# A change to a kernel

A Trainium2 kernel in raw Bass. Each change is traced through the code before it is run; then its result is given, and at the end why.

## The inputs

From the reference program:

~~~python
D_MODEL = 1024
BATCH = 1
SEQ = 512
DEPTH = 1
D_MIX = D_MODEL
D_HGRN = D_MIX // 2
N_HGRN_HEADS = 4
HGRN_HEAD_DIM = D_HGRN // N_HGRN_HEADS
D_CONV = D_MIX - D_HGRN
N_CONV_GROUPS = 8
CONV_WIDTH = 31
D_FF = 2816
CHUNK = 64
ALPHA = (2.0 * DEPTH) ** 0.25
BETA = (8.0 * DEPTH) ** -0.25
LN_EPS = 1e-5
RMS_EPS = 1e-6
D_IN = 4 * D_HGRN + 2 * D_CONV
_first_inputs = first_inputs
_narrow_inputs = first_inputs
D_MIX_2 = D_MODEL
GM_HEADS = 8
GM_WIDTH = D_MIX_2 // 2
GM_HEAD_DIM = GM_WIDTH // GM_HEADS
GM_CHUNK = 128
DN_HEADS = 4
DN_WIDTH = D_MIX_2 - GM_WIDTH
DN_HEAD_DIM = DN_WIDTH // DN_HEADS
DN_CHUNK = 64
CONV_K = 4
COL_GM = 0
COL_Q = COL_GM + 2 * GM_WIDTH
COL_K = COL_Q + DN_WIDTH
COL_V = COL_K + DN_WIDTH
COL_Z = COL_V + DN_WIDTH
COL_A = COL_Z + DN_WIDTH
COL_B = COL_A + DN_HEADS
D_IN_2 = COL_B + DN_HEADS
PEER_HEADS = 8
N_KEYS = 128
N_EXPERTS = N_KEYS * N_KEYS
PEER_QUERY_DIM = 256
PEER_HALF = PEER_QUERY_DIM // 2
PEER_TOPK = 16
PEER_BLOCK = 128
def setup_inputs(seed=0):
    out = dict(first_inputs(seed))
    for name, value in second_inputs(seed + 1).items():
        if name != "x":
            out[name + "_2"] = value
    for name, value in third_inputs(seed + 2).items():
        if name != "x":
            out[name + "_3"] = value
    return out
def setup_inputs(seed=0):
    import zlib
    import numpy as np
    out = dict(_drawn_inputs(seed))
    spreads = {}
    factors = {'norm1_w_2': 3.101,
     'meta_tokens_3': 3.191,
     'norm1_w_3': 8.0,
     'ret_norm_w_3': 6.246,
     'conv_b_3': 54.947,
     'dt_bias_3': 7.789,
     'a_log_3': 8.0,
     'd_skip_3': 39.491,
     'ssd_norm_w_3': 35.536,
     'norm2_w_3': 14.357,
     'norm2_w_2': 4.016,
     'peer_u_2': 2.917}
    for name, (base, spread) in spreads.items():
        noise = np.random.default_rng([zlib.crc32(name.encode()), seed]).standard_normal(out[name].shape)
        drawn = base * np.exp(spread * noise) if base else spread * noise
        out[name] = jnp.asarray(drawn.astype(out[name].dtype))
    for name, factor in factors.items():
        out[name] = (out[name] * factor).astype(out[name].dtype)
    return out
~~~

## The kernel

This version passes the check below. Parts that the changes do not touch are left out, as marked.

~~~python
import math
from contextlib import ExitStack
import concourse.bass as bass
from concourse import mybir
F32 = mybir.dt.float32
F32R = mybir.dt.float32r
BF16 = mybir.dt.bfloat16
I32 = mybir.dt.int32
U32 = mybir.dt.uint32
ACT = mybir.ActivationFunctionType
ALU = mybir.AluOpType
AX = mybir.AxisListType
P = 128
LINE, HOME = 512, 160
RING = 4
D = 1024
DB = D // P
T = 512
NC = T // P
FF1 = 2816
ALPHA = 2.0 ** 0.25
BETA_LN_EPS = 1e-5
RMS_EPS = 1e-6
class Program:
    def __init__(self, nc, dram):
        self.nc, self.dram, self.n, self.used, self.at = nc, dram, 0, [], 0
    def sems(self, ctx, *names):
        self.n += 1
        new = [self.nc.alloc_semaphore(f"{name}_{self.n}") for name in names]
        self.used += new
        return new
# ... lines 32 to 35 left out
    def sb(self, ctx, name, shape, dt=F32):
        self.n += 1
        before = self.at
        ctx.callback(self.back, before)
        self.at = before + (4 * math.prod(shape[1:]) + 31) // 32 * 32
        return ctx.enter_context(self.nc.sbuf_tensor(f"{name}_{self.n}", shape, dt))
# ... lines 42 to 46 left out
    def sb_right(self, ctx, name, shape, dt=F32):
# ... lines 48 to 54 left out
class Parts:
    def __init__(self, p, ctx, name, shape, lined=True):
        if lined:
            p.lined(ctx)
        self.hi = p.sb(ctx, name + "_hi", shape, F32R)
        self.lo = p.sb(ctx, name + "_lo", shape, F32R)
    def rest(self, nc, at, value):
        return nc.vector.tensor_tensor(self.lo[at], value, self.hi[at].bitcast(F32), ALU.subtract)
    def products(self, other):
        return (self.hi, other.hi), (self.hi, other.lo), (self.lo, other.hi)
class Later(Parts):
    def __init__(self, p, name, shape):
        self.p, self.name, self.shape = p, name, shape
    def place(self, ctx):
        Parts.__init__(self, self.p, ctx, self.name, self.shape)
        return self
class Rows(Parts):
    def __init__(self, parts):
        self.hi = parts.hi[:].rearrange("p u (k e) -> p u k e", k=DB)
        self.lo = parts.lo[:].rearrange("p u (k e) -> p u k e", k=DB)
class Section(Parts):
    def __init__(self, parts, a, b):
        self.hi, self.lo = parts.hi[:, a:b, :], parts.lo[:, a:b, :]
class Tally:
    def __init__(self, p, squares, slot=0):
        self.p, self.squares, self.total, self.scratch = p, squares, p.tally[:, slot, :], p.tally[:, 1 - slot, :]
        self.updated, self.added = p.sems(None, "updated", "added")
        if squares:
            (self.squared,) = p.sems(None, "squared")
        p.nc.gpsimd.memset(self.total, 0.0).then_inc(self.added, 1)
    def take(self, dve, x, n):
        nc = self.p.nc
        dve.wait_ge(self.updated, n + 1)
        dve.wait_ge(self.added, n + 1)
        if self.squares:
            nc.vector.tensor_tensor(self.scratch, at_block(x, n), at_block(x, n), ALU.mult).then_inc(self.squared, 1)
            dve.wait_ge(self.squared, n + 1)
# ... lines 92 to 97 stand in the diff
        self.hi_ready, self.lo_ready = p.sems(ctx, "hi_ready", "lo_ready")
    def tensor(self, pe):
        pass
    def scalar(self, act):
        for k in range(self.kb):
            if self.arrived is not None:
                act.wait_ge(self.arrived[k], 16)
            self.p.nc.scalar.activation(self.parts.hi[:, k, :], self.src[:, k, :], ACT.Copy).then_inc(self.hi_ready, 1)
    def vector(self, dve, first_weights=None, second_weights=None):
        if first_weights is not None:
            first_weights()
            second_weights()
        for k in range(self.kb):
            dve.wait_ge(self.hi_ready, k + 1)
            self.parts.rest(self.p.nc, (slice(None), k, slice(None)), self.src[:, k, :]).then_inc(self.lo_ready, 1)
class RootSplit:
    def __init__(self, p, ctx, src, parts, kb, gain, tally, rstd):
        self.p, self.src, self.parts, self.kb, self.gain, self.tally, self.rstd = p, src, parts, kb, gain, tally, rstd
        self.eps_col = p.sb(ctx, "eps_col", [P, 2])
        self.sums = p.ps(ctx, "sums", [P, 512])
        self.hi_ready, self.lo_ready, self.eps_set, self.summed, self.rooted, self.rstd_ready = p.sems(
            ctx, "hi_ready", "lo_ready", "eps_set", "summed", "rooted", "rstd_ready")
    def tensor(self, pe):
        self.p.nc.tensor.matmul(self.sums[:], self.p.ones, self.tally.total, start=True, stop=True).then_inc(self.summed, 1)
    def scalar(self, act):
        nc = self.p.nc
        for k in range(self.kb):
            nc.scalar.activation(self.parts.hi[:, k, :], self.src[:, k, :], ACT.Copy, scale=self.gain[:, k:k + 1]) \
                .then_inc(self.hi_ready, 1)
            if k == 0:
                act.wait_ge(self.eps_set, 1)
# ... lines 129 to 145 left out
class Norm:
    def __init__(self, p, ctx, src, dst, kb, width, eps, gain, bias=None, center=True, func=ACT.Identity,
                 parts=None, first=0, after=None, squares=None, rstd=None, root_in_bank=False, tally=None, lo_ready=None, lo_from=0, sums=None):
        self.p, self.src, self.kb, self.width, self.eps = p, src, kb, width, eps
        self.gain, self.bias, self.center, self.func = gain, bias, center, func
        self.parts, self.first, self.after = parts, first, after
        self.tally, self.lo_from = tally, lo_from
# ... lines 153 to 155 left out
        self.sq = p.sb(ctx, "squares", [P, 4, width])[:] if squares is None else squares
        self.slots = self.sq.shape[1]
        self.dst = dst
        self.eps_col = p.sb(ctx, "eps_col", [P, 2])
        self.sums = p.ps(ctx, "sums", [P, 2 if center else 1, halves, 512])[:] if sums is None else sums
# ... lines 161 to 163 left out
            self.rstd = p.sb(ctx, "rstd", [P, width])[:] if rstd is None else rstd
        self.eps_set, self.rms_ready, self.rstd_ready, self.scaled, self.sq_used = p.sems(
            ctx, "eps_set", "rms_ready", "rstd_ready", "scaled", "sq_used")
# ... lines 167 to 169 left out
            self.mean_ready, self.centered = p.sems(ctx, "mean_ready", "centered")
        if bias is not None:
            (self.done,) = p.sems(ctx, "done")
        if parts is not None:
            (self.hi_ready,) = p.sems(ctx, "hi_ready")
            (self.lo_ready,) = p.sems(ctx, "lo_ready") if lo_ready is None else (lo_ready,)
    def out(self, k):
        return self.dst[:, k, :] if self.dst is not None else self.sq[:, k % self.slots, :]
    def halved(self, ap):
        return ap if len(self.spans) == 1 else ap.rearrange("p (a t) -> p a t", a=2)
    def total(self, s):
        n = self.spans[0][1]
        return self.sums[:, s, 0, 0:n] if len(self.spans) == 1 else self.sums[:, s, :, 0:n]
# ... lines 183 to 185 left out
    def tensor(self, pe):
        nc, kb = self.p.nc, self.kb
        if self.center and self.tally is not None:
            nc.tensor.matmul(self.total(0), self.p.ones, self.tally.total, start=True, stop=True).then_inc(self.mean_ready, 1)
        elif self.center:
# ... lines 191 to 195 left out
            last.then_inc(self.mean_ready, 1)
        if self.sums_of == 1:
            nc.tensor.matmul(self.total(0), self.p.ones, self.tally.total, start=True, stop=True).then_inc(self.sq_used, 1)
            return
        for k in range(kb):
            pe.wait_ge(self.sq_ready, k + 1)
            for j, (c, n) in enumerate(self.spans):
                last = nc.tensor.matmul(self.sums[:, 1 if self.center else 0, j, 0:n], self.p.ones,
                                        self.sq[:, k % self.slots, c:c + n], start=(k == 0), stop=(k == kb - 1))
            last.then_inc(self.sq_used, 1)
    def scalar(self, act):
        nc, kb, center = self.p.nc, self.kb, self.center
        act.wait_ge(self.eps_set, 1)
        nc.scalar.activation(self.eps_col[:, 1:2], self.eps_col[:, 0:1], ACT.Sqrt)
        for k in range(kb if self.sums_of == kb else 0):
            if center:
                act.wait_ge(self.centered, k + 1)
            else:
                self.source_ready(act, k)
            if k >= self.slots:
                act.wait_ge(self.sq_used, k - self.slots + 1)
            nc.scalar.activation(self.sq[:, k % self.slots, :], (self.dst if center else self.src)[:, k, :], ACT.Square) \
                .then_inc(self.sq_ready, 1)
# ... lines 219 to 225 stand in the diff
            if self.parts is not None:
                if self.bias is not None:
                    act.wait_ge(self.done, k + 1)
                nc.scalar.activation(self.parts.hi[:, k, self.first:self.first + self.width], self.out(k), ACT.Copy) \
                    .then_inc(self.hi_ready, 1)
    def vector(self, dve, first_weights=None, second_weights=None):
        nc, kb = self.p.nc, self.kb
        lag = 3 if self.dst is not None else min(2, self.slots - 1)
        nc.vector.memset(self.eps_col[:, 0:1], self.eps).then_inc(self.eps_set, 1)
        if self.center:
            dve.wait_ge(self.mean_ready, 1)
            for k in range(kb):
                nc.vector.scalar_tensor_tensor(out=self.halved(self.dst[:, k, :]), in0=self.total(0), scalar=-1.0 / (kb * P),
                                               in1=self.halved(self.src[:, k, :]), op0=ALU.mult, op1=ALU.add) \
                    .then_inc(self.centered, 1)
        if first_weights is not None and self.sums_of == kb:
            first_weights()
            second_weights()
        dve.wait_ge(self.rms_ready, 1)
        nc.vector.reciprocal(self.rstd, self.rstd).then_inc(self.rstd_ready, 1)
        if first_weights is not None and self.sums_of == 1:
            first_weights()
        dve.wait_ge(self.rstd_ready, 1)
        x = self.dst if self.center else self.src
        for k in range(kb + lag):
            if k < kb:
                if self.dst is None and k >= self.slots:
                    dve.wait_ge(self.lo_ready, self.lo_from + k - self.slots + 1)
                nc.vector.scalar_tensor_tensor(out=self.out(k), in0=x[:, k, :], scalar=self.gain[:, k:k + 1],
                                               in1=self.rstd, op0=ALU.mult, op1=ALU.mult).then_inc(self.scaled, 1)
            if self.parts is not None and k >= lag:
                dve.wait_ge(self.hi_ready, k - lag + 1)
                self.parts.rest(nc, (slice(None), k - lag, slice(self.first, self.first + self.width)), self.out(k - lag)) \
                    .then_inc(self.lo_ready, 1)
# ... lines 260 to 265 stand in the diff
        self.squares, self.sums = squares, sums
        self.both = p.sb(ctx, "both_gains", [P, DB])
        self.scale = p.sb(ctx, "scale", [P, 2, T])
        self.eps = p.sb(ctx, "eps", [P, 2])
        self.warm = p.sb(ctx, "warm", [P, 1])
        self.gain2 = gain2
        self.prepared, self.sq_ready, self.paired, self.summed, self.merged, self.rooted, self.inverted, self.scaled, \
            self.hi_ready, self.lo_ready, self.renewed = p.sems(
                ctx, "prepared", "sq_ready", "paired", "summed", "merged", "rooted", "inverted", "scaled", "hi_ready",
                "lo_ready", "renewed")
    def tensor(self, pe):
        for m in range(DB):
            pe.wait_ge(self.paired, m + 1)
            last = self.p.nc.tensor.matmul(self.sums[:, m % 2, :], self.p.ones, self.squares[:, 2 * m, :],
                                           start=(m < 2), stop=(m >= DB - 2))
        last.then_inc(self.summed, 1)
    def scalar(self, act):
        nc = self.p.nc
        for n in range(2 * DB):
            k = 2 * (n // 4) + n % 2
            gain = self.gain1[:, k:k + 1] if n % 4 >= 2 else 1.0
            nc.scalar.activation(self.squares[:, n, :], self.x[:, k, :], ACT.Square, scale=gain).then_inc(self.sq_ready, 1)
# ... lines 288 to 294 left out
        for k in range(DB):
            act.wait_ge(self.scaled, k + 1)
# ... lines 297 to 338 left out
class Placed:
    def __init__(self, p, ctx, src, dst, width):
        self.p, self.src, self.dst, self.width = p, src, dst, width
        self.hi_placed, self.lo_placed = p.sems(ctx, "hi_placed", "lo_placed")
    def tensor(self, pe):
        pass
    def scalar(self, act):
        nc, n = self.p.nc, self.width
        nc.scalar.activation(self.dst.hi[:, :, 0:n], self.src.hi[:].bitcast(F32), ACT.Copy).then_inc(self.hi_placed, 1)
        nc.scalar.activation(self.dst.lo[:, :, 0:n], self.src.lo[:].bitcast(F32), ACT.Copy).then_inc(self.lo_placed, 1)
    def vector(self, dve):
        pass
class SiluOf:
    def __init__(self, p, ctx, src, dst):
        self.p, self.src, self.dst = p, src, dst
        (self.done,) = p.sems(ctx, "silu_done")
    def tensor(self, pe):
        pass
    def scalar(self, act):
        self.p.nc.scalar.activation(self.dst[:], self.src, ACT.Silu).then_inc(self.done, 1)
    def vector(self, dve):
        dve.wait_ge(self.done, 1)
class Landed:
    def __init__(self, landed, count):
        self.landed, self.count = landed, count
    def tensor(self, pe):
        pe.wait_ge(self.landed, 16 * self.count)
    def scalar(self, act):
        act.wait_ge(self.landed, 16 * self.count)
    def vector(self, dve):
        dve.wait_ge(self.landed, 16 * self.count)
# ... lines 370 to 384 left out
def linear(p, name, w, kb, nb, x, act_out=None, dve_out=None, width=T, x_from=0, slots=RING,
           sp_beside=None, before=None, stages=None, also=None,
           unrolled=False, tensor_beside=None, vector_end=None, tensor_unit=None):
# ... lines 388 to 393 left out
    with ExitStack() as ctx:
        ring = p.sb(ctx, "w_ring", [P, slots, kg, P])
        landed = p.sems(ctx, *[f"w_landed{u}" for u in range(slots)])
        bank_free = p.sems(ctx, *[f"bank_free{j}" for j in range(lot)])
        hi_ready, w_ready, units_done = p.sems(ctx, "hi_ready", "w_ready", "units_done")
# ... lines 399 to 505 left out
            def first_weights():
                split_block(0, 0)
            def second_weights():
                if m == 1:
                    split_block(0, 1)
# ... lines 511 to 528 left out
def projections(p, x, w, spans, lot, act_out, dve_out, stages, also, banks=None, pe_beside=None):
# ... lines 530 to 533 left out
        bank_free = p.sems(ctx, *[f"bank_free{j}" for j in range(lot)])
        hi_ready, w_ready, units_done = p.sems(ctx, "hi_ready", "w_ready", "units_done")
# ... lines 536 to 602 left out
    def out(act, i, j, n, psum, bank_free):
        return p.nc.scalar.activation(at_block(dst, n, 2 if len(psum.shape) == 3 else 1), psum, func)
    return out
def residual_out(p, x, gate, tally=None):
# ... lines 607 to 616 left out
def swiglu_up(p, w, x, hidden, stages, also):
    nc = p.nc
    with ExitStack() as ctx:
        room = p.sb(ctx, "room", [P, 4, T])
# ... lines 621 to 623 left out
        def act_out(act, i, j, n, psum, bank_free):
            if j % 2:
                return
            nc.scalar.activation(silu[:, j // 2, :], psum, ACT.Silu).then_inc(silu_ready, 1)
        def dve_out(dve, i, j, n, psum, bank_free):
# ... lines 629 to 649 left out
def in_projection_and_convolution(p, x_parts, proj, upad, conv_w, conv_b, mix, tables_landed, stages, also):
    nc, d = p.nc, p.dram
    with ExitStack() as ctx:
# ... lines 653 to 656 left out
        def act_out(act, i, j, n, psum, bank_free):
            func = ACT.Sigmoid if i in (1, 2, 3) else ACT.Copy
            nc.scalar.activation(proj[:, n, :], psum, func).then_inc(evicted, 1)
            act.wait_ge(evicted, n + 1)
            act.sem_inc(bank_free[j], 1)
        def dve_out(dve, i, j, n, psum, bank_free):
# ... lines 663 to 683 left out
        def vector_end(dve):
            dve.wait_ge(own_tap, len(own_taps))
        linear(p, "in1", d["w_in1"], DB, 24, x_parts, act_out=act_out, dve_out=dve_out, stages=stages, also=also,
               unrolled=True, vector_end=vector_end)
ADA_RING = 4
ADA_ROWS = 3 * DB
class Modulation:
    def __init__(self, p, c_cols, mod, half):
        self.p, self.c_cols, self.mod, self.half = p, c_cols, mod, half
    def place(self, ctx):
# ... lines 694 to 696 left out
        self.sums = p.ps(ctx, "mod_sums", [P, 3 * DB])
# ... lines 698 to 707 left out
        first = (4 * i + u) * 2
# ... lines 709 to 714 left out
        first = (2 * i + j) * 4
# ... lines 716 to 734 left out
    def end(self, dve):
# ... lines 736 to 738 left out
        self.p.nc.vector.tensor_tensor(self.mod[:, at:at + n], self.sums[:], self.c_cols[:, DB + at:DB + at + n], ALU.add) \
            .then_inc(self.mod_ready, 1)
        dve.wait_ge(self.mod_ready, 1)
def first_block(p, x, mod, cols, c_cols, arrived, inputs_ready):
    nc, d = p.nc, p.dram
    with ExitStack() as ctx:
        ln1_g, ln1_b, ln2_g, ln2_b = (cols[:, DB * i:DB * i + DB] for i in range(4))
        hg, cb, cg, cbeta, lb0, lb1 = (cols[:, 48 + 4 * i:52 + 4 * i] for i in range(6))
        def ffn(w1, w2, prepare, tally, fetch_x=None, beside=None):
            with ExitStack() as c:
                hidden = Parts(p, c, "hidden", [P, FF1 // P, T])
                def up(fetch_down):
                    also = {RING - 1: fetch_down}
                    if fetch_x is not None:
                        also[0] = fetch_x
                    with ExitStack() as c2:
# ... lines 755 to 777 stand in the diff
            mix = p.sb(c, "mix", [P, DB, T])
            with ExitStack() as c2:
                proj = p.sb(c2, "proj", [P, 24, T])
                upad = p.sb(c2, "upad", [P, 4, TAPS - 1 + T])
                conv_w = p.sb(c2, "conv_w", [P, 4, TAPS])
                masks = p.sb(c2, "masks", [P, LEVELS + 1, P])
                keep = p.sb(c2, "keep", [P, HEADS1 * T], F32)
                tables_landed, = p.sems(c2, "tables_landed")
                def fetch_tables():
                    for to, source in ((conv_w, "conv_w1"), (masks, "level_masks"), (keep, "scan_keep")):
                        nc.sync.dma_start(to[:], d[source]).then_inc(tables_landed, 16)
# ... lines 789 to 809 stand in the diff
    H, W = HEADS1, HEADS1 * T
    NT = H * NC
    f, gate, q, v_raw = (proj[:, i:i + 4, :].rearrange("p a t -> p (a t)") for i in (8, 12, 16, 20))
    with ExitStack() as ctx:
        b = p.sb(ctx, "b", [P, W])
        lb = p.sb(ctx, "lb", [P, 3, H])
        decay = p.sb(ctx, "decay", [P, 2, W])
# ... lines 817 to 823 left out
        def diagonals(act, first, last):
            for n in range(first, last):
# ... lines 826 to 828 left out
                nc.scalar.activation(diag[:, n % 2, :], p.ident, ACT.Copy, scale=consts[:, cb_, j:j + 1]).then_inc(diag_ready, 1)
# ... lines 830 to 869 left out
        with ExitStack() as c2:
# ... lines 871 to 897 left out
            def _(pe):
                for g in range(8):
# ... lines 900 to 904 left out
                    src = v_raw if g < 4 else kd[:, 0, :]
# ... lines 906 to 909 left out
        with ExitStack() as c2:
# ... lines 911 to 927 left out
            def _(dve):
# ... lines 929 to 938 left out
                def take(s):
                    for h in range(H):
                        dve.wait_ge(scored, H * s + h + 1)
                        nc.vector.copy_predicated(scores[:, NC * h:NC * h + NC, :],
                                                  over(masks[:, s:s + 1, :].bitcast(I32), [P, NC, P]), score_ps[:, h]) \
                            .then_inc(masked, 1)
# ... lines 945 to 986 left out
        with ExitStack() as c2:
# ... lines 988 to 991 left out
            b_exp, q_exp, kv_ready, state_ready, o_ready, sq_ready, gated, scaled = p.sems(
                c2, "b_exp", "q_exp", "kv_ready", "state_ready", "o_ready", "sq_ready", "gated", "scaled")
            eb = decay[:, 0, :]
            sq = kd[:, 0, :]
# ... lines 996 to 1071 left out
class HeadRows:
    def __init__(self, p, ctx, nb, eps, scale, room=None, sums=None):
        self.p, self.nb, self.eps, self.scale = p, nb, eps, scale
# ... lines 1075 to 1082 left out
        self.eps_col = p.sb(ctx, "eps_col", [nb, 2])
        self.sums = p.ps(ctx, "sums", [nb, T])[:] if sums is None else sums
        self.prepared, self.summed, self.rooted, self.inverted, self.rounded, self.apart, self.spread = p.sems(
            ctx, "prepared", "summed", "rooted", "inverted", "rounded", "apart", "spread")
# ... lines 1087 to 1103 left out
        self.p.nc.scalar.activation(self.root, self.sums, ACT.Sqrt, bias=self.eps_col[:, 0:1], scale=self.scale) \
# ... lines 1105 to 1123 left out
def head_norm(p, o, gate, gain, dst, nb, eps=RMS_EPS, scale=1.0 / P):
    nc = p.nc
    with ExitStack() as ctx:
        sq = p.sb(ctx, "sq", [P, nb, T])
        norm_ = HeadRows(p, ctx, nb, eps, scale)
        banks = p.ps(ctx, "spread", [P, 4, T])
        sq_ready, scaled, gated = p.sems(ctx, "sq_ready", "scaled", "gated")
# ... lines 1131 to 1159 left out
def short_conv(p, ctx, dst, w, width, bias=None, w_landed=None):
# ... lines 1161 to 1164 left out
    def act_out(act, i, j, n, psum, bank_free):
        halves = 2 if len(psum.shape) == 3 else 1
        out = raw[:, j, :] if halves == 1 else raw[:, j, :].rearrange("p (a t) -> p a t", a=2)
        nc.scalar.activation(out, psum, ACT.Copy).then_inc(raw_ready, 1)
        act.wait_ge(convolved, n + 1)
        return nc.scalar.activation(at_block(dst, n), acc[:, j, :], ACT.Silu,
                                    bias=0.0 if bias is None else bias[:, bass.ds(n, 1)])
    def dve_out(dve, i, j, n, psum, bank_free):
# ... lines 1173 to 1178 left out
        for lag in range(1, DCONV):
# ... lines 1180 to 1185 left out
class ShortConv:
    def __init__(self, p, ctx, dst, w, width):
        self.p, self.dst, self.w, self.width = p, dst, w, width
        self.raw = p.sb(ctx, "raw", [P, 2, width])
        self.acc = p.sb(ctx, "acc", [P, 2, width])
        self.raw_ready, self.tap, self.convolved, self.placed = p.sems(ctx, "raw_ready", "tap", "convolved", "placed")
    def scalar(self, act, n, psum, bank_free):
        nc, j = self.p.nc, n % 2
        nc.scalar.activation(self.raw[:, j, :], psum, ACT.Copy).then_inc(self.raw_ready, 1)
        act.wait_ge(self.convolved, n + 1)
        nc.scalar.activation(self.dst[:, n, :], self.acc[:, j, :], ACT.Silu).then_inc(self.placed, 1)
        act.wait_ge(self.placed, n + 1)
        act.sem_inc(bank_free, 1)
    def vector(self, dve, n):
        nc, width, j = self.p.nc, self.width, n % 2
# ... lines 1201 to 1203 left out
        for lag in range(1, DCONV):
# ... lines 1205 to 1238 left out
def second_block(p, x, mod, cols, cols1, sum3):
    nc, d = p.nc, p.dram
    with ExitStack() as ctx:
        gains = p.sb(ctx, "gains", [P, 2, DB])
        ln3 = cols1[:, 4 * DB:6 * DB].rearrange("p (a k) -> p a k", a=2)
        norm1, norm2, gm_norm, o_norm = (cols[:, a:b] for a, b in ((56, 64), (64, 72), (80, 84), (84, 88)))
        sh1, sc1, gt1, sh2, sc2, gt2 = (mod[:, DB * i:DB * i + DB] for i in range(6))
        with ExitStack() as c:
            gain_ready, = p.sems(c, "gain_ready")
            block = c.enter_context(nc.Block())
            @block.vector
            def _(dve):
                for i, (w, sc) in enumerate(((norm1, sc1), (norm2, sc2))):
                    nc.vector.scalar_tensor_tensor(out=gains[:, i, :], in0=sc, scalar=1.0, in1=w,
                                                   op0=ALU.add, op1=ALU.mult).then_inc(gain_ready, 1)
                dve.wait_ge(gain_ready, 2)
        with ExitStack() as c:
            mix = p.sb(c, "mix", [P, DB, T])
            squares = Tally(p, True, 1)
            def mixed(fetch_out2):
                fetch_out2()
                mixer2(p, x, mix, ln3, gains[:, 0, :], sh1, gm_norm, o_norm, sum3)
            mix_parts = Later(p, "mix", [P, DB, T])
            linear(p, "out2", d["w_out2"], DB, DB, mix_parts, dve_out=residual_out(p, x, gt1, squares), before=mixed,
                   stages=lambda c2: [Split(p, c2, mix, mix_parts.place(c2), DB)])
        p.clear_semaphores()
        picked = Picked(p, ctx)
        with ExitStack() as c:
            h2 = Parts(p, c, "h2", [P, DB, T])
            def normed_tokens(c2):
                return [Norm(p, c2, x, None, DB, T, RMS_EPS, gains[:, 1, :], sh2, center=False, parts=h2, tally=squares)]
            picked.rank_in(c)
            query_scores(p, h2, picked, normed_tokens)
# ... lines 1272 to 1275 left out
def mixer2(p, x, mix, ln3, gain, shift, gm_norm, o_norm, sum3):
# ... lines 1277 to 1293 left out
def project_and_gate(p, x, h, mix, qkv, z, ln3, gain, shift, gm_norm, sum3, causal, conv_w, landed, steps, mixer_tables):
    nc, d = p.nc, p.dram
    V, U, QKV, Z = range(0, 4), range(4, 8), range(8, 20), range(20, 24)
    with ExitStack() as ctx:
        h_parts = Parts(p, ctx, "h", [P, DB, T])
        steps.prepare(h_parts)
        uv = p.sb(ctx, "uv", [P, 8, T])
        v = uv[:, 4:8, :]
        v_rows = p.sb(ctx, "v_rows", [P, NC, 4, P])
        squares = v_rows[:].rearrange("p c b n -> p (c b n)").rearrange("p (b t) -> p b t", t=T)
        wT = p.sb(ctx, "wT", [P, GM_HEADS, P])
        bs = p.sb(ctx, "bs", [P, 4, P])
        rstd = p.sb(ctx, "v_rstd", [P, T])
        eps_col = p.sb(ctx, "v_eps", [P, 1])
        side = p.ps(ctx, "side", [P, 5, T])
        steps.place(ctx, uv[:, 4:8, :], (side[:, 2, :], side[:, 3, :], side[:, 4, :]))
        evicted, prepared, squared, summed, rooted, inverted, v_scaled, turned, rows_taken, mixed, biased, gated = p.sems(
            ctx, "evicted", "prepared", "squared", "summed", "rooted", "inverted", "v_scaled", "turned", "rows_taken", "mixed",
            "biased", "gated")
        conv = ShortConv(p, ctx, qkv, conv_w, T)
        tables = (*mixer_tables, (wT[:], d["gm_ws"]), (bs[:], d["gm_bs"]))
# ... lines 1315 to 1322 stand in the diff
            if n == U[0]:
                for b in range(4):
                    pe.wait_ge(squared, b + 1)
                    last = nc.tensor.matmul(side[:, 0, :], p.ones, squares[:, b, :], start=(b == 0), stop=(b == 3))
                last.then_inc(summed, 1)
            if n == U[2]:
                pe.wait_ge(rooted, 1)
                for b in range(4):
                    pe.wait_ge(v_scaled, b + 1)
                    for c in range(NC):
                        last = nc.tensor.transpose(side[:, b, c * P:c * P + P], v[:, b, c * P:c * P + P], p.ident)
                    last.then_inc(turned, 1)
            steps.tensor(pe, n)
            if n in range(Z[0] - 1, Z[3]):
                b = n - Z[0] + 1
                pe.wait_ge(rows_taken, 4)
                for j in range(2):
# ... lines 1340 to 1344 left out
                    last.then_inc(mixed, 1)
        def act_out(act, n, j, psum, bank_free):
            if n in V or n in U:
                nc.scalar.activation(uv[:, (n + 4) % 8, :], psum, ACT.Gelu_apprx_tanh).then_inc(evicted, 1)
                act.wait_ge(evicted, n + 1)
                act.sem_inc(bank_free, 1)
            if n == V[3]:
                for b in range(4):
                    nc.scalar.activation(squares[:, b, :], v[:, b, :], ACT.Square).then_inc(squared, 1)
# ... lines 1354 to 1369 left out
        def dve_out(dve, n, j, psum, bank_free, units_done):
# ... lines 1371 to 1400 left out
class DeltaSteps:
    FIRST_HEAD = 8
    def __init__(self, p, ctx, h, qkv, small, w_ab):
        self.p, self.qkv, self.small, self.w_ab, H = p, qkv, small, w_ab, HEADS2
        self.left, self.right, self.grown, self.decayed = h[:, 0, :], h[:, 1, :], h[0:H, 2, :], h[0:H, 3, :]
        self.g_row, self.keep, self.lo, self.raw = h[0:H, 4, :], h[0:H, 5, :], h[0:H, 6, :], h[0:2 * H, 7, :]
        self.tiny, self.square_room = h[:, 6, :], h[:, 7, :]
        self.beta = p.sb(ctx, "beta", [P, NC, H])
        self.head_mask = p.sb(ctx, "head_mask", [P, H])
    def place(self, ctx, room, banks):
        p, H = self.p, HEADS2
        self.banks, self.bank = banks, banks[2]
        self.parts = Parts(p, ctx, "w_ab", [P, DB, 2 * H], lined=False)
        self.pre, self.g, self.dt, self.u, self.s, self.z, self.acc = (
            self.tiny[:, j * NC * H:(j + 1) * NC * H].rearrange("p (c h) -> p c h", h=H) for j in range(7))
        self.squares = (self.square_room, room[:, 3, :])
# ... lines 1417 to 1500 left out
    def vector(self, dve, n):
# ... lines 1502 to 1507 left out
        def tiles(ap):
# ... lines 1509 to 1586 left out
        through = p.sb(ctx, "through", [P, NC, H])
# ... lines 1588 to 1687 left out
            def take(m):
                act.wait_ge(turned, m + 1)
                rows = v_rows if m < H else k_rows
                nc.scalar.activation(rows[:, m % H * NC:m % H * NC + NC, :].rearrange("p a t -> p (a t)"), turn_ps[:, m % 2, :],
                                     ACT.Copy).then_inc(turn_taken, 1)
# ... lines 1693 to 1740 left out
        first_ready, first_turned, begun, level_ready, y_ready, y_taken, z_ready, updated, drawn, spread, q_grown, rows_grown = p.sems(
            ctx, "first_ready", "first_turned", "begun", "level_ready", "y_ready", "y_taken", "z_ready", "updated", "drawn", "spread",
            "q_grown", "rows_grown")
# ... lines 1744 to 1841 left out
def delta_chain(p, qkv, beta, through, attn, v_rows, k_rows, k_grown, XT, o):
# ... lines 1843 to 1845 left out
    with ExitStack() as ctx:
        WT = p.sb(ctx, "WT", [P, NC - 1, H, P])
        vn = p.sb(ctx, "vn", [P, 2, H, P])
        S = p.sb(ctx, "S", [P, 2, H, P])
# ... lines 1850 to 2047 left out
        def take(act, n):
            act.wait_ge(scored, n + 1)
            nc.scalar.activation(scores[:, :, n, :], s_ps[:, n % 2], ACT.Copy).then_inc(taken, 1)
# ... lines 2051 to 2115 left out
    for tiles, tasks in phases:
# ... lines 2117 to 2144 left out
        total = p.sb(ctx, "total", [P, H, 1])
# ... lines 2146 to 2152 left out
        hi_ready, w_ready = picked.u_hi_ready, picked.u_ready
# ... lines 2154 to 2263 left out
            def take(g):
                lot = g // LOT_GROUPS
                act.wait_ge(group_done, g + 1)
                if lot >= 2:
                    act.wait_ge(lot_stored[lot % 2], 16 * (lot // 2))
                t = g % LOT_GROUPS * GROUP_TOKENS
                nc.scalar.activation(staging[:, lot % 2, :, t:t + GROUP_TOKENS],
                                     gates_ps[:, g % 4].rearrange("p t a -> p a t"), ACT.Copy).then_inc(group_taken, 1)
# ... lines 2272 to 2415 left out
            def rest(n):
                dve.wait_ge(hi_ready, n + 1)
                w.rest(nc, (slice(None), n % 2), ring[:, n % RING3]).then_inc(w_ready, 1)
# ... lines 2419 to 2473 left out
        sums = p.sb(ctx, "sums", [P, 2, D])
        out_ps = p.ps(ctx, "out_ps", [P, DB, T])
        act_landed, gate_landed, first_landed = picked.act_landed, picked.gate_landed, picked.first_landed
        v_hi_ready, v_ready, multiplied, w_hi_ready, w_ready, tile_done, added = p.sems(
            ctx, "v_hi_ready", "v_ready", "multiplied", "w_hi_ready", "w_ready", "tile_done", "added")
        used, gelu_ready, share_ready, cleared, joined, turned = p.sems(
            ctx, "used", "gelu_ready", "share_ready", "cleared", "joined", "turned")
# ... lines 2481 to 2580 left out
SSD_HEADS = 16
# ... lines 2582 to 2587 left out
        last = Norm(p, ctx, x, x, DB, T, RMS_EPS, gain, center=False, tally=squares)
# ... lines 2589 to 2642 left out
        relu_done, squared, rounded = p.sems(ctx, "relu_done", "squared", "rounded")
        def act_out(act, i, j, n, psum, bank_free):
            whole = at_block(hidden.lo, n).bitcast(F32)
            act.wait_ge(relu_done, n + 1)
            nc.scalar.activation(whole, tally.total, ACT.Square).then_inc(squared, 1)
            act.wait_ge(squared, n + 1)
            nc.scalar.activation(at_block(hidden.hi, n), whole, ACT.Copy).then_inc(rounded, 1)
# ... lines 2650 to 2659 left out
    def __init__(self, p, ctx, dst, tables, swapped, t0, width):
        self.p, self.dst, self.swapped, self.width = p, dst, swapped, width
        self.placed, self.swap_ready, self.turned, self.added = p.sems(ctx, "placed", "swap_ready", "turned", "added")
        self.cos, self.sin = tables[:, 0, t0:t0 + width], tables[:, 1, t0:t0 + width]
    def halved(self, ap):
        return ap if self.width <= 512 else ap.rearrange("p (a t) -> p a t", a=2)
    def scalar(self, act, h, j, psum):
        for to, by in ((0, 64), (64, 0)):
            self.p.nc.scalar.activation(self.halved(self.swapped[to:to + 64, j, 0:self.width]), psum[by:by + 64], ACT.Copy) \
                .then_inc(self.swap_ready, 1)
# ... lines 2670 to 2681 left out
    def __init__(self, p, ctx, hn):
        self.p, self.hn = p, hn
        NT3, S = len(TILES3), SSD_HEADS
        self.left, self.right = (p.sb(ctx, n, [P, T])[:] for n in ("left", "right"))
        self.mask = p.sb(ctx, "mask", [P, S])
        self.dt = p.sb(ctx, "dt", [P, NT3, S])
        self.col = p.sb(ctx, "col", [P, 2, NT3, S])
        self.through = p.sb(ctx, "through", [P, NT3, S])
    def place(self, ctx, small_room, row_room, side):
        p, NT3, S = self.p, len(TILES3), SSD_HEADS
        self.side = side
        at = 0
        def take(n):
            nonlocal at
            at += n
            return small_room[:, at - n:at]
        self.small = take(2 * S).rearrange("p (a h) -> p a h", a=2)
        self.w_dt = take(DB * S).rearrange("p (k h) -> p k h", k=DB)
        self.parts = Parts(p, ctx, "w_dt", [P, DB, S], lined=False)
# ... lines 2701 to 2718 left out
        nc, S, NT3, side, ident = self.p.nc, SSD_HEADS, len(TILES3), self.side, self.p.ident
# ... lines 2720 to 2750 left out
        nc, S, side = self.p.nc, SSD_HEADS, self.side
# ... lines 2752 to 2783 left out
        nc, p, S, NT3, side = self.p.nc, self.p, SSD_HEADS, len(TILES3), self.side
# ... lines 2785 to 2877 left out
            side = p.ps(c, "side", [P, 2, T])
# ... lines 2879 to 2965 left out
def ssd(p, hn, dst, conv_b, d_skip, gain, before, steps):
    nc, d = p.nc, p.dram
    G, R, S, W = SSD_GROUPS, SSD_HEADS // SSD_GROUPS, SSD_HEADS, 64
# ... lines 2969 to 2982 left out
        eps_col = p.sb(ctx, "eps_col", [P, 1])
        left, right, mask, dt, col, through = steps.left, steps.right, steps.mask, steps.dt, steps.col, steps.through
# ... lines 2985 to 2994 left out
        rstd = p.tally
# ... lines 2996 to 3301 left out
        "w_out1": tiled(a["w_out"][0]),
# ... lines 3303 to 3326 left out
        "w_out2": tiled(a["w_out"][0]),
# ... lines 3328 to 3371 left out
        mod = p.sb(ctx, "mod", [P, 6 * DB])
# ... lines 3373 to 3376 left out
        p.tally = p.sb(ctx, "tally", [P, 2, T])
        p.ident, p.ones, p.unit_gain = consts[:, 0, :], consts[:, 1, :], consts[:, 1, 0:DB]
# ... lines 3379 to 3389 left out
        sum3 = first_block(p, x, mod, cols1, cols2[:, 0:7 * DB], arrived, inputs_ready)
# ... lines 3391 to 3393 left out
def kernel(**inputs):
# ... lines 3395 to 3402 left out
    dram = {n: nc.dram_tensor(n, v.shape, mybir.dt.from_np(v.dtype), kind="ExternalInput").ap()
# ... lines 3404 to 3408 left out
~~~

## The check

Each version is built for the chip and then run in the instruction-level simulator with its race detector on. The run must end, and the outputs must be finite and agree with the reference within bounds. A version can fail by a data race, a semaphore race, a deadlock, NaN or inf, wrong values, a read of memory that it has not written, or a refusal by the build. The simulator fills memory that was never written with NaN and refuses most reads of bytes that still belong to an earlier tile. The race detector takes semaphore waits and drains, with what follows from them, as order. Queue order serves between TensorE's matmuls and transposes, except in the row-tile case below; on another engine it does not order a compute instruction's write after an earlier compute instruction's read, whatever the distance. It also counts as data races, when nothing orders them, two engines on one PSUM bank and 32-partition quadrant, reads included; two matmuls from different row tiles of one tiling mode into one bank and quadrant; and two Pool instructions in which different Q7 cores both read or both write the same 16 partitions, the cores being counted from each operand's start partition. A wait on an engine's compute instruction covers its earlier compute instructions. Most reads of SBUF or PSUM bytes last written under another tensor's name are refused, padding included.

## Change 1, to the kernel above

~~~diff
--- before.py
+++ after.py
@@ -92,6 +92,40 @@
             nc.vector.tensor_tensor(self.total, self.total, self.scratch, ALU.add).then_inc(self.added, 1)
         else:
             nc.vector.tensor_tensor(self.total, self.total, at_block(x, n), ALU.add).then_inc(self.added, 1)
+class Moments:
+    def __init__(self, p):
+        self.p, self.total, self.squares = p, p.tally[:, 0, :], p.tally[:, 1, :]
+        self.updated, self.added, self.apart, self.squared, self.collected = p.sems(
+            None, "updated", "added", "apart", "squared", "collected")
+    def place(self, ctx):
+        self.tiles = self.p.sb(ctx, "apart", [P, 2, T])
+    def act_out(self, act, i, j, n, psum, bank_free):
+        if 1 <= n < DB - 1:
+            act.wait_ge(self.apart, n)
+            self.p.nc.scalar.activation(self.tiles[:, n % 2, :], self.tiles[:, n % 2, :], ACT.Square).then_inc(self.squared, 1)
+    def collect(self, dve, n):
+        nc = self.p.nc
+        dve.wait_ge(self.squared, n)
+        if n == 1:
+            nc.vector.tensor_copy(self.squares, self.tiles[:, 1, :]).then_inc(self.collected, 1)
+        else:
+            dve.wait_ge(self.collected, n - 1)
+            nc.vector.tensor_tensor(self.squares, self.squares, self.tiles[:, n % 2, :], ALU.add).then_inc(self.collected, 1)
+    def take(self, dve, x, n):
+        nc = self.p.nc
+        dve.wait_ge(self.updated, n + 1)
+        if n == 0:
+            nc.vector.tensor_copy(self.total, x[:, 0, :]).then_inc(self.added, 1)
+            return
+        if n < DB - 1:
+            nc.vector.tensor_tensor(self.tiles[:, n % 2, :], x[:, n, :], x[:, 0, :], ALU.subtract).then_inc(self.apart, 1)
+        dve.wait_ge(self.added, n)
+        nc.vector.tensor_tensor(self.total, self.total, x[:, n, :], ALU.add).then_inc(self.added, 1)
+        if n >= 2:
+            self.collect(dve, n - 1)
+        if n == DB - 1:
+            dve.wait_ge(self.added, DB)
+            dve.wait_ge(self.collected, DB - 2)
 class Split:
     def __init__(self, p, ctx, src, parts, kb, arrived=None):
         self.p, self.src, self.parts, self.kb, self.arrived = p, src, parts, kb, arrived
@@ -219,7 +253,10 @@
         act.wait_ge(self.sq_used, self.sums_of)
         nc.scalar.activation(self.halved(self.rstd), self.total(1 if center else 0), ACT.Sqrt, bias=self.eps_col[:, 0:1],
                              scale=1.0 / (kb * P)).then_inc(self.rms_ready, 1)
-        for k in range(kb):
+        self.shift_and_split(act)
+    def shift_and_split(self, act):
+        nc = self.p.nc
+        for k in range(self.kb):
             act.wait_ge(self.scaled, k + 1)
             if self.bias is not None:
                 nc.scalar.activation(self.out(k), self.out(k), self.func, bias=self.bias[:, k:k + 1]).then_inc(self.done, 1)
@@ -260,6 +297,69 @@
         dve.wait_ge(self.scaled, kb)
         if first_weights is not None and self.sums_of == 1:
             second_weights()
+class LayerNorm(Norm):
+    def __init__(self, p, ctx, x, eps, gain, bias, moments, room, parts=None, rstd=None, sums=None):
+        Norm.__init__(self, p, ctx, x, x, DB, T, eps, gain, bias, parts=parts, squares=room, rstd=rstd, sums=sums, tally=moments)
+        self.within, self.between, self.last, self.minus = (self.sq[:, i, :] for i in range(4))
+        self.deviated, self.squared, self.joined, self.negative = p.sems(ctx, "deviated", "squared", "joined", "negative")
+    def tensor(self, pe):
+        nc, m = self.p.nc, self.tally
+        nc.tensor.matmul(self.total(0), self.p.ones, m.total, start=True, stop=True).then_inc(self.mean_ready, 1)
+        pe.wait_ge(self.negative, 1)
+        pe.wait_ge(self.squared, 1)
+        nc.tensor.matmul(self.total(1), self.minus[:, 0:P], self.within, start=True, stop=False)
+        pe.wait_ge(self.joined, 1)
+        nc.tensor.matmul(self.total(1), self.p.ones, m.squares, start=False, stop=False)
+        pe.wait_ge(self.squared, 3)
+        nc.tensor.matmul(self.total(1), self.p.ones, self.between, start=False, stop=True).then_inc(self.sq_used, 1)
+    def scalar(self, act):
+        nc = self.p.nc
+        act.wait_ge(self.eps_set, 1)
+        nc.scalar.activation(self.eps_col[:, 1:2], self.eps_col[:, 0:1], ACT.Sqrt)
+        for n, (tile, scale) in enumerate(((self.within, DB ** -0.5), (self.last, 1.0), (self.between, DB ** -0.5))):
+            act.wait_ge(self.deviated, n + 1)
+            nc.scalar.activation(tile, tile, ACT.Square, scale=scale).then_inc(self.squared, 1)
+        act.wait_ge(self.sq_used, 1)
+        nc.scalar.activation(self.rstd, self.total(1), ACT.Sqrt, bias=self.eps_col[:, 0:1], scale=1.0 / (DB * P)) \
+            .then_inc(self.rms_ready, 1)
+        self.shift_and_split(act)
+    def vector(self, dve, first_weights=None, second_weights=None):
+        nc, x, m, lag, ahead = self.p.nc, self.src, self.tally, 3, 4
+        nc.vector.memset(self.eps_col[:, 0:1], self.eps).then_inc(self.eps_set, 1)
+        nc.vector.memset(self.minus[:, 0:P], -1.0).then_inc(self.negative, 1)
+        nc.vector.scalar_tensor_tensor(out=self.within, in0=x[:, 0, :], scalar=-float(DB), in1=m.total,
+                                       op0=ALU.mult, op1=ALU.add).then_inc(self.deviated, 1)
+        nc.vector.tensor_tensor(self.last, x[:, DB - 1, :], x[:, 0, :], ALU.subtract).then_inc(self.deviated, 1)
+        dve.wait_ge(self.mean_ready, 1)
+        nc.vector.scalar_tensor_tensor(out=self.between, in0=self.total(0), scalar=-1.0 / P, in1=m.total,
+                                       op0=ALU.mult, op1=ALU.add).then_inc(self.deviated, 1)
+        dve.wait_ge(self.squared, 2)
+        nc.vector.tensor_tensor(m.squares, m.squares, self.last, ALU.add).then_inc(self.joined, 1)
+        dve.wait_ge(self.deviated, 3)
+        def center(k):
+            nc.vector.scalar_tensor_tensor(out=x[:, k, :], in0=self.total(0), scalar=-1.0 / (DB * P), in1=x[:, k, :],
+                                           op0=ALU.mult, op1=ALU.add).then_inc(self.centered, 1)
+        for k in range(ahead):
+            center(k)
+        if first_weights is not None:
+            first_weights()
+        dve.wait_ge(self.rms_ready, 1)
+        nc.vector.reciprocal(self.rstd, self.rstd).then_inc(self.rstd_ready, 1)
+        dve.wait_ge(self.rstd_ready, 1)
+        for k in range(DB + lag):
+            if k < DB:
+                dve.wait_ge(self.centered, k + 1)
+                nc.vector.scalar_tensor_tensor(out=self.out(k), in0=x[:, k, :], scalar=self.gain[:, k:k + 1],
+                                               in1=self.rstd, op0=ALU.mult, op1=ALU.mult).then_inc(self.scaled, 1)
+                if k + ahead < DB:
+                    center(k + ahead)
+            if k == 1 and second_weights is not None:
+                second_weights()
+            if self.parts is not None and k >= lag:
+                dve.wait_ge(self.hi_ready, k - lag + 1)
+                self.parts.rest(nc, (slice(None), k - lag, slice(self.first, self.first + self.width)), self.out(k - lag)) \
+                    .then_inc(self.lo_ready, 1)
+        dve.wait_ge(self.scaled, DB)
 class TwiceNormed:
     def __init__(self, p, ctx, x, parts, first, gain1, gain2, squares, sums):
         self.p, self.x, self.parts, self.first, self.gain1 = p, x, parts, first, gain1
@@ -755,23 +855,23 @@
                         x_parts = Parts(p, c2, "x", [P, DB, T])
                         swiglu_up(p, w1, x_parts, hidden, lambda c3, room: prepare(c3, x_parts, room), also)
                 take = residual_out(p, x, 0.5 / ALPHA, tally)
-                if beside is None:
-                    linear(p, "down", w2, FF1 // P, DB, hidden, dve_out=take, before=up)
-                    return
                 def dve_out(dve, i, j, n, psum, bank_free):
                     take(dve, i, j, n, psum, bank_free)
                     beside.vector(dve, i, j)
-                linear(p, "down", w2, FF1 // P, DB, hidden, dve_out=dve_out, before=up, sp_beside=beside.sync,
-                       stages=beside.place, unrolled=True, tensor_beside=beside.tensor, vector_end=beside.end)
-        def layer_norm(c, g, b, parts, tally, **room):
-            return [Norm(p, c, x, x, DB, T, BETA_LN_EPS / ALPHA ** 2, g, b, parts=parts, tally=tally, **room)]
+                def place(c3):
+                    tally.place(c3)
+                    return beside.place(c3)
+                linear(p, "down", w2, FF1 // P, DB, hidden, act_out=tally.act_out, dve_out=dve_out, before=up,
+                       sp_beside=beside.sync, stages=place, unrolled=True, tensor_beside=beside.tensor, vector_end=beside.end)
+        def layer_norm(c, g, b, parts, moments, room, rstd=None):
+            return [LayerNorm(p, c, x, BETA_LN_EPS / ALPHA ** 2, g, b, moments, room, parts, rstd)]
         def fetch_x():
             for k in range(DB):
                 nc.sync.dma_start(x[:, k, :], d["xT"][:, k, :]).then_inc(arrived[k], 16)
         def split_inputs(c, x_parts, room):
             inputs_ready()
             return [Split(p, c, x, x_parts, DB, arrived)]
-        sum1 = Tally(p, False)
+        sum1 = Moments(p)
         ffn(d["ffn1_up"], d["ffn1_down"], split_inputs, sum1, fetch_x, Modulation(p, c_cols, mod, 0))
         p.clear_semaphores()
         with ExitStack() as c:
@@ -789,21 +889,22 @@
                 with ExitStack() as c3:
                     x_parts = Parts(p, c3, "x", [P, DB, T])
                     in_projection_and_convolution(p, x_parts, proj, upad, conv_w, cb, mix, tables_landed,
-                                                  lambda c4: layer_norm(c4, ln1_g, ln1_b, x_parts, sum1, squares=proj[:, 0:4, :],
-                                                                        rstd=proj[:, 4, :]),
+                                                  lambda c4: layer_norm(c4, ln1_g, ln1_b, x_parts, sum1, proj[:, 0:4, :], proj[:, 4, :]),
                                                   {RING - 1: fetch_tables})
                 hgrn_and_conv(p, proj, mix, hg, cb, lb0, lb1, upad, conv_w, masks, keep)
             mix_parts = Parts(p, c, "mix", [P, DB, T])
             def split_mix(c2):
+                sum2.place(c2)
                 first = Split(p, c2, mix, mix_parts, 4)
                 return [first, Norm(p, c2, mix[:, 4:8, :], mix[:, 4:8, :], 4, T, BETA_LN_EPS, cg, bias=cbeta, func=ACT.Silu,
                                     parts=Section(mix_parts, 4, 8), lo_ready=first.lo_ready, lo_from=4)]
-            sum2 = Tally(p, False, 1)
-            linear(p, "out1", d["w_out1"], DB, DB, mix_parts, dve_out=residual_out(p, x, 1.0 / ALPHA, sum2), stages=split_mix)
+            sum2 = Moments(p)
+            linear(p, "out1", d["w_out1"], DB, DB, mix_parts, act_out=sum2.act_out, dve_out=residual_out(p, x, 1.0 / ALPHA, sum2),
+                   stages=split_mix, unrolled=True)
         p.clear_semaphores()
-        sum3 = Tally(p, False)
+        sum3 = Moments(p)
         ffn(d["ffn2_up"], d["ffn2_down"], lambda c, x_parts, room: layer_norm(
-            c, ln2_g, ln2_b, x_parts, sum2, squares=room), sum3, beside=Modulation(p, c_cols, mod, 1))
+            c, ln2_g, ln2_b, x_parts, sum2, room), sum3, beside=Modulation(p, c_cols, mod, 1))
         return sum3
 def hgrn_and_conv(p, proj, mix, norm_g, conv_b, lb_l0, lb_l1, upad, consts, masks, keep):
     nc, d = p.nc, p.dram
@@ -1315,8 +1416,8 @@
         def normed_tokens(c, banks):
             for to, source in tables:
                 nc.sync.dma_start(to, source).then_inc(landed, 16)
-            done = Norm(p, c, x, x, DB, T, BETA_LN_EPS / ALPHA ** 2, ln3[:, 0, :], ln3[:, 1, :], tally=sum3,
-                        squares=uv[:, 0:4, :], rstd=rstd[:], sums=side[:, 0:2, :].unsqueeze(2))
+            done = LayerNorm(p, c, x, BETA_LN_EPS / ALPHA ** 2, ln3[:, 0, :], ln3[:, 1, :], sum3, uv[:, 0:4, :],
+                             rstd=rstd[:], sums=side[:, 0:2, :].unsqueeze(2))
             return [done, Norm(p, c, x, h, DB, T, RMS_EPS, gain, shift, center=False, parts=h_parts, after=done,
                                squares=uv[:, 4:8, :], sums=side[:, 2:3, :].unsqueeze(2))]
         def pe_beside(pe, n):
~~~

### Trace

1. The diff in order.
   - New `Moments`: `p.tally[:, 0, :]` holds sums, `p.tally[:, 1, :]` holds squares, a new two-slot `tiles` of 4096 bytes, five semaphores.
   - `Norm.scalar`: its tail becomes `shift_and_split`.
   - New `LayerNorm`: four rooms in `sq`, `sums` slots 0 and 1, four further semaphores.
   - `ffn`: `Moments` for `tally`, an `act_out` added, `tiles` placed in the stage context; `layer_norm` builds `LayerNorm`.
   - `sum1`, `sum2`, `sum3` become `Moments(p)`; the "out1" linear gets `act_out` and `unrolled=True`.
   - `project_and_gate`: `LayerNorm` with `sum3`, room `uv[:, 0:4, :]`, sums `side[:, 0:2, :]`.

2. `Moments.take`, trips by hand. n=0: `tensor_copy` of x0 into `total`, `added`=1. n=1: tiles[1] = x1 - x0, `apart`=1; waits `added`>=1; total += x1. n=2: tiles[0], `apart`=2; total; `collect(1)` waits `squared`>=1 and copies tiles[1] to `squares`. n=3: tiles[1] is rewritten. n=7: no subtract; `collect(6)` waits `squared`>=6 and `collected`>=5, then `added`>=8 and `collected`>=6. The ACT side squares n=1..6, six increments. Counts agree.
   Is the rewrite of tiles[1] at n=3 ordered after the DVE read in `collect(1)`? `dve.wait_ge(self.updated, n + 1)` stands before it. If `updated` comes from the residual DVE instruction of unit 3, issued after `collect(1)`, the wait covers that read. The increment is in the left-out lines of `residual_out`; the old `Tally` used the same semaphore after the same update. No fault is printed here.

3. Deadlock between ACT and DVE: ACT at unit n waits `apart`>=n, issued by DVE in the same unit before DVE waits for anything of that unit from ACT. DVE at unit n waits `squared`>=n-1, of the unit before. No printed cycle. The weight splitting between units is in left-out lines of `linear`.
   `1 <= n < DB - 1` needs a Python integer; all three linears pass `unrolled=True`. `tiles` lives in the stage context, as do the `mod_sums` that `Modulation` uses during units. In `split_mix`, `sum2` is bound before `linear` calls the closure. Growth is 4096 bytes; the total cannot be formed.

4. `LayerNorm` arithmetic. With d_k = x_k - x_0, `within` becomes (sum d)^2/8 and is subtracted by the -1 matrix; `squares` holds d_1^2..d_6^2, plus `last`^2 from `joined`; `between` becomes (total - mean over partitions)^2/8. For independent entries of variance s: -7s + 14s + s = 8s, the required sum. The formula is right provided that `squares` still holds the six terms.

5. `LayerNorm` ordering. `minus` is written before `negative`, which PE awaits. ACT squares `within`, `last`, `between` after `deviated` 1, 2, 3, and PE awaits `squared` 1 and 3 and `joined`. DVE reads slot 0 of `sums` while PE writes slot 1: different banks, since T fp32 values fill one 2 KiB bank by the Trainium skill's PSUM page. The Sqrt reads slot 1 after `sq_used`. `center(0)` overwrites x0, read by `within`; `dve.wait_ge(self.deviated, 3)` covers it and the `last` read of x7. `scaled` for k waits `centered`>=k+1. The `hi_ready` wait precedes each `rest`. These close.

6. Who owns `p.tally` at each time? `sum1`: written in the first "down", read in "in1". `sum2`: written in "out1", read in the second `ffn` up. `sum3`: written in the second "down", read in `project_and_gate`. Previously `sum3 = Tally(p, False)` used slot 0 only for its sum. Now `sum3.squares` is slot 1, live from the second "down" until the `LayerNorm` of `project_and_gate`.

7. Does anything write slot 1 in between? `second_block`, unchanged, has `squares = Tally(p, True, 1)` before `linear(p, "out2", ...)`. The constructor sets `self.total` to `p.tally[:, slot, :]` with slot 1 and issues `p.nc.gpsimd.memset(self.total, 0.0).then_inc(self.added, 1)`. `mixer2`, which receives `sum3`, runs only in `mixed`, passed as `before=mixed`. The memset is therefore issued before the `LayerNorm` that reads `m.squares`, and hits the same bytes.

8. Is the memset ordered against `nc.vector.tensor_tensor(m.squares, m.squares, self.last, ALU.add)`? That instruction stands behind `mean_ready` and `squared`>=2; PE's read stands behind `joined`. None of these comes from GpSimd. The only semaphore of the memset is the new Tally's `added`, awaited solely in `Tally.take` during "out2", much later. The Trainium skill's overview states that the engines are independent and synchronize only through semaphores. So on the printed lines the Pool write and the DVE read and write of slot 1 are unordered: a data race.

9. Could a block boundary order it? The memset stands outside a Block, after the gains Block. That Block ends, with an explicit `dve.wait_ge(gain_ready, 2)`, before the memset is issued, so its boundary cannot order the memset. A wait on Pool in the left-out lines of `mixer2`, `prepare` or `projections` is possible but not printed.

10. What follows if it were ordered? Slot 1 would be zero, then only `last`^2 is added. The sum becomes about -7s + 2s + s = -4s, so `ACT.Sqrt` would get a negative argument and NaN is likely. Also the `squares` Tally would start from `last`^2 rather than zero in "out2". No ordering of the memset before `LayerNorm` gives a right result. An order after its last read is also absent.

11. The other two layer norms have no such writer between. `sum2` and `sum3` are now built without a memset, and their first writes are `tensor_copy`, so neither slot needs initialising.

12. Ranking: the unordered memset against the DVE access to `p.tally[:, 1, :]` is met first, before the Sqrt that would turn the lost squares into NaN. The forecast is a data race; NaN is the next candidate if an unseen barrier orders the memset.

Verdict before the run: it fails with a data race (chance of passing: 3 in 100).

### Result

The version failed with a data race.

~~~text
RaceCondition: Single-core race (core 0)
READ(tally_9) without proper synchronization with prior op WRITE(tally_9) which is Pool instruction #15, but this READ is only synchronized with Pool instructions through #14.
Prior Instruction I-5743 :  PL Memset out=[dt.float32@tally_9_set+512:[[1024, 128], [1, 512]]] mode=Const constant=0  update:S[added_169]++1
Current Instruction I-6859 : DVE TensorTensor wait:S[squared_215]>=2 out=[dt.float32@tally_9_set+512:[[1024, 128], [1, 512]]] in=[dt.float32@tally_9_set+512:[[1024, 128], [1, 512]], dt.float32@uv_188_set+1024:[[4096, 128], [1, 512]]] op=AluOpType.add  update:S[joined_215]++1
~~~

## Trying a fix

Steps 7 and 8 found it: `I-5743`, Pool instruction #15, is the `Tally(p, True, 1)` memset (`added_169`); `I-6859` is the `joined_215` add, covered only through #14. Step 10 shows that a wait alone is no cure: the memset must follow `mixer2`.

~~~diff
--- before.py
+++ after.py
@@ -1356,10 +1356,15 @@
         with ExitStack() as c:
             mix = p.sb(c, "mix", [P, DB, T])
-            squares = Tally(p, True, 1)
+            squares = take = None
             def mixed(fetch_out2):
+                nonlocal squares, take
                 fetch_out2()
                 mixer2(p, x, mix, ln3, gains[:, 0, :], sh1, gm_norm, o_norm, sum3)
+                squares = Tally(p, True, 1)
+                take = residual_out(p, x, gt1, squares)
+            def dve_out(dve, i, j, n, psum, bank_free):
+                return take(dve, i, j, n, psum, bank_free)
             mix_parts = Later(p, "mix", [P, DB, T])
-            linear(p, "out2", d["w_out2"], DB, DB, mix_parts, dve_out=residual_out(p, x, gt1, squares), before=mixed,
+            linear(p, "out2", d["w_out2"], DB, DB, mix_parts, dve_out=dve_out, before=mixed,
                    stages=lambda c2: [Split(p, c2, mix, mix_parts.place(c2), DB)])
         p.clear_semaphores()
~~~

The six squares now survive until `LayerNorm` has used them, and slot 1 is zeroed before "out2", whose `take` still waits for `added` to reach 1. No semaphore count or space changes. The risk is the opposite order: the memset needs the DVE and PE accesses inside `mixer2` to be finished for Pool, which likely rests on the block boundaries, as the earlier memsets of reused slots did. That `linear` runs `before` ahead of its units is also likely. Chance of passing: 86 in 100.

The patched version passed the check.

The patched version passes: the memset is now issued after `mixer2` and before "out2". That cures the fault; the whole change stays, and only the early zeroing of the slot is given up. The forecast's two "likely" points, on block boundaries and on when `linear` runs `before`, are guesses at left-out lines; the pass shows that the checker finds an order, not what supplies it. The try says that the memset must follow `mixer2`; strictly it must follow only the last access to the six squares, PE's matmul on `m.squares` inside `mixer2`. The patched version was not run on a chip.

## Why change 1 failed

The deciding rule, from the Trainium skill's overview, is that engines synchronize only through semaphores.

In the passing kernel `sum3 = Tally(p, False)` lived in slot 0, and `Norm` took its squares elsewhere, so the memset of slot 1 met no live bytes.

A chip could be harmed: a memset landing between the last `collect` and the add wipes the six squares, and "out2" then starts from `last`^2 rather than zero (not run).

The trace in hindsight. The cause found is the real one, and steps 7 and 8 decided it. The sums in step 10 recount: -7s + 2s + s = -4s, for a memset that lands after the last `collect` and before the add; NaN from it was not run. The result settles the doubt of step 9: no left-out wait or block boundary orders Pool #15 before the add. The doubts of steps 2 and 3, which rested on `residual_out` and `linear` in left-out lines, are settled as far as the check goes by the patched version, which keeps that code and passes.

To carry over. When a change lets a value stay longer in a shared buffer slot, list every later object built on that slot, and check whether its constructor already issues a write, such as a memset on another engine, that comes before the value's last read or is not ordered after it.
